# A change to a kernel

A Trainium2 kernel in raw Bass. Each change is traced through the code before it is run; then its result is given, and at the end why.

## The inputs

From the reference program:

~~~python
D_MODEL = 1024
BATCH = 1
SEQ = 512
DEPTH = 4
N_MIXERS = 3
EXPAND = 2
D_INNER = EXPAND * D_MODEL
POOL_WINDOWS = (2, 4, 8, 16)
N_POOL_GROUPS = len(POOL_WINDOWS)
POOL_GROUP = D_INNER // N_POOL_GROUPS
CONV_WIDTH = 3
N_HEADS = 16
QK_NOPE_DIM = 128
QK_ROPE_DIM = 64
V_HEAD_DIM = D_INNER // N_HEADS
Q_LORA_RANK = 384
KV_LORA_RANK = 256
MLA_IN_DIM = Q_LORA_RANK + KV_LORA_RANK + QK_ROPE_DIM + D_INNER
ATTN_SCALE = (QK_NOPE_DIM + QK_ROPE_DIM) ** -0.5
ROPE_BASE = 10000.0
Q_BLOCK = 128
NORM_EPS = 1e-6
MAX_POS_OFFSET = 1024
N_POOL = (DEPTH + 2) // 3
N_CONV = (DEPTH + 1) // 3
N_MLA = DEPTH // 3
DEPTH_2 = 1
HEAD_DIM = 64
SWA_HEADS = 4
SWA_KV_HEADS = 2
SWA_WINDOW = 128
SWA_BLOCK = 128
MOBA_HEADS = 4
MOBA_BLOCK = 256
MOBA_TOPK = 3
MOBA_QCHUNK = 64
DN_HEADS = 4
DN_HEAD_DIM = 128
DN_CONV = 4
DN_CHUNK = 64
D_FF = 2816
FFN_CONV = 3
NEG_INF = -1e30
SWA_Q = SWA_HEADS * HEAD_DIM
SWA_KV = SWA_KV_HEADS * HEAD_DIM
MOBA_W = MOBA_HEADS * HEAD_DIM
def setup_inputs(seed=0):
    out = dict(first_inputs(seed))
    for name, value in second_inputs(seed + 1).items():
        if name != "x":
            out[name + "_2"] = value
    return out
def setup_inputs(seed=0):
    import zlib
    import numpy as np
    out = dict(_drawn_inputs(seed))
    spreads = {}
    factors = {'mla_norm': 8.0,
     'mla_q_norm': 8.0,
     'mla_kv_norm': 8.0,
     'swa_sinks_2': 64.0,
     'ffn_conv_b_2': 3.436}
    for name, (base, spread) in spreads.items():
        noise = np.random.default_rng([zlib.crc32(name.encode()), seed]).standard_normal(out[name].shape)
        drawn = base * np.exp(spread * noise) if base else spread * noise
        out[name] = __import__('jax').numpy.asarray(drawn.astype(out[name].dtype))
    for name, factor in factors.items():
        out[name] = (out[name] * factor).astype(out[name].dtype)
    return out
~~~

## The kernel

This version passes the check below. Parts that the changes do not touch are left out, as marked.

~~~python
import concourse.bass as bass
import concourse.mybir as mybir
from contextlib import ExitStack
F32 = mybir.dt.float32
F32R = mybir.dt.float32r
I32 = mybir.dt.int32
ALU = mybir.AluOpType
ACT = mybir.ActivationFunctionType
AX = mybir.AxisListType
P = 128
S = 512
D = 1024
DI = 2048
DT = D // P
IT = DI // P
# ... lines 16 to 33 left out
RING = 4
BANKS = 4
PHASES = ("pool0", "conv", "mla", "pool1", "mixer", "ffn")
PARAMS = {}
# ... lines 38 to 46 left out
CONSTS = {}
_at = 0
for _name, _n in (("ident", P), ("swap", P), ("causal", P), ("poolfix", 4 * PAD), ("freq", 2), ("phase", 2),
                  ("eps", 1), ("eps2", 1)):
    CONSTS[_name] = _at
    _at += _n
NCONSTS = _at
# ... lines 54 to 93 left out
        self.made = 0
# ... lines 95 to 101 left out
OUT_ORDER = (0, 1, 2, 4, 5, 6, 7, 3)
BIASES = 8
HEADS = range(4)
CHUNKS = S // CHUNK
PAIRS = 2 * CHUNKS
EARLY_OUT = 3
SPARE_BANK = 0
LN2 = 0.6931471805599453
FIRST_Z = "z1"
LAST_Z = "z3"
RESIDUAL_ON_PE = (0, 1, 3, 5, 6)
LOG_AND_EXP = "natural_log_exp_and_others"
def mixer_steps():
    def each(*names):
# ... lines 116 to 125 stand in the diff
        dve += (each(f"e{l + 1}") if l < LEVELS - 1 else []) + each(f"xt{l}")
        act += each(f"yc{l}") + ([("fill", 2 * l - 2), ("fill", 2 * l - 1)] if l <= BIASES // 2 else [])
    pe += [("s", 0)] + each("wh") + each("wt") + each("u") + [("s", 1), ("av", 0), ("av", 1), ("o", 0), ("su", 0), ("av", 2), ("av", 3)]
    act += each("nw") + [("avc", 0), ("avc", 1), ("ex", 0), ("oc", 0), ("avc", 2), ("avc", 3), ("ex", 1)]
    dve += [("mx", 0)] + each("uc") + [("mx", 1), ("st", 0), ("rs", 0)]
    def turned(k):
        pe.append(("t", k))
        act.append(("pc", k))
    def valued(k):
        if k >= 0:
            pe.append(("pv", k))
            act.append(("mc", k))
    for c in range(1, CHUNKS):
        a, b = 2 * c, 2 * c + 1
# ... lines 140 to 162 left out
    dve += [("rs", PAIRS - 1), "scaled"] + each("on")
# ... lines 164 to 184 left out
def program(nc, x_in, stream, params_in, consts_in, consts2_in, pos_in, out, phases):
    ctx = ExitStack()
    with ctx:
        def sb(name, shape, dt=F32, on=ctx):
            return on.enter_context(nc.sbuf_tensor(name, shape, dt))
# ... lines 190 to 192 left out
        consts = sb("consts_sb", [P, NCONSTS])
# ... lines 194 to 198 left out
        late = ExitStack()
# ... lines 200 to 205 left out
        late.close()
        late = ExitStack()
# ... lines 208 to 210 left out
        late.close()
        late = ExitStack()
        v_heads = sb("v_heads", [P, 2, 4, S], F32, late)
        pr = sb("pr", [P, 2, 2, S], F32, late)
        pt = sb("pt", [P, 2, 2, S], F32, late)
        late.close()
        xh = sb("xh", [P, DT, S], F32R)
        xl = sb("xl", [P, DT, S], F32R)
        w_stage = sb("w_stage", [P, RING, S])
        w_hi = sb("w_hi", [P, RING, S], F32R)
        w_lo = sb("w_lo", [P, RING, S], F32R)
        stat_over = ExitStack()
        bias_b = sb("bias_b", [P, 4, S], F32, stat_over)
        stat_over.close()
        stat_over = ExitStack()
# ... lines 226 to 231 stand in the diff
        sq = sb("sq", [P, 2, S])
        ssum = sb("ssum", [P, S])
        cs = sb("cs", [P, S])
        ssum_gain = cs
        prod = sb("prod", [P, S])
        r_final = prod
        spare = ExitStack()
        act_l = sb("act_l", [P, FT, S], F32R, spare)
        act_h = sb("act_h", [P, FT, S], F32R, spare)
        zone = ExitStack()
        upad = sb("upad", [P, 2, PAD + S], F32, zone)
        wsum = sb("wsum", [P, S], F32, zone)
        z4 = sb("z4", [P, 4, S], F32, zone)
        zone.close()
        zone = ExitStack()
# ... lines 247 to 251 left out
        zone.close()
        zone = ExitStack()
# ... lines 254 to 256 left out
        zone.close()
        spare.close()
        over = ExitStack()
# ... lines 260 to 271 left out
        zs = sb("zs", [P, IT, S], F32, over)
        lat_l = sb("lat_l", [P, 5, S], F32R, over)
        q_sin = sb("q_sin", [P, S], F32, over)
        qn = sb("qn", [P, 2, 2, S], F32, over)
        kn = sb("kn", [P, 2, 2, S], F32, over)
        qr = sb("qr", [P, 2, S], F32, over)
        sn = sb("sn", [P, S], F32, over)
        og = sb("og", [P, 2, S], F32, over)
        over.close()
        over = ExitStack()
        mixed = sb("mixed", [P, DT, S], F32, over)
        kb, decay = mixed[:, 0:4, :], mixed[:, 4:8, :]
        zc = sb("zc", [P, 4, S], F32, over)
        qf = sb("qf", [P, 4, S], F32, over)
        a_q = sb("a_q", [P, 2, S], F32, over)
        raw = sb("raw", [P, S], F32, over)
        rows = sb("rows", [P, S], F32, over)
        a_kv = sb("a_kv", [P, 2, S], F32, over)
        b_v = sb("b_v", [P, 2, S], F32, over)
        reset = sb("reset", [P, S], F32, over)
        cy = sb("cy", [P, 2, S], F32, over)
        kf = sb("kf", [P, 4, S], F32, over)
        vf = sb("vf", [P, 4, S], F32, over)
        b_q = sb("b_q", [P, 2, S], F32, over)
        b_k = sb("b_k", [P, 2, S], F32, over)
        xt = sb("xt", [P, 4, 4, CHUNK], F32, over)
        sb("behind_xt", [P, 4, 4, CHUNK], F32, over)
        squares_over = ExitStack()
        squares8 = sb("squares8", [P, 8, S], F32, squares_over)
        squares_over.close()
        vbeta = sb("vbeta", [P, 4, 4, P], F32, over)
        kdec = sb("kdec", [P, 4, 4, P], F32, over)
        state = sb("state", [P, 4, P], F32, over)
        vnew = sb("vnew", [P, S], F32, over)
        consts2 = sb("consts2_sb", [P, NCONSTS2], F32, over)
        cpad = sb("cpad", [P, 4 + S], F32, over)
        cols = sb("cols", [P, 4, 68], F32, over)
        ceg = sb("ceg", [P, 4, 4], F32, over)
        cbe = sb("cbe", [P, 4, 4], F32, over)
        ckd = sb("ckd", [P, 4, 4], F32, over)
        absy = std
        bias_a = cy.rearrange("p a (h k) -> p (a h) k", k=2 * P)
        egl = sb("egl", [P, 4, 8], F32, over)
        soft = sb("soft", [P, 2, 3, 2], F32, over)
        nega = sb("nega", [P, 1], F32, over)
        less_sinks = sb("less_sinks", [P, 4], F32, over)
        over.close()
        proj = ctx.enter_context(nc.psum_tensor("proj", [P, BANKS, S], F32))
        aux = ctx.enter_context(nc.psum_tensor("aux", [P, 4, S], F32))
# ... lines 321 to 327 left out
        slot_free = sem("slot_free")
        taken = sem("taken")
# ... lines 330 to 378 left out
        mix_pe, mix_dve, mix_act = sem("mix_pe"), sem("mix_dve"), sem("mix_act")
        PE_STEP, DVE_STEP, ACT_STEP = (Steps(names) for names in mixer_steps())
# ... lines 381 to 384 left out
        def level(l):
            return consts2[:, l * CHUNK:l * CHUNK + CHUNK].unsqueeze(1).broadcast_to([P, 4, CHUNK])
        def head_bank(h, i):
            return (aux if i == 0 else proj)[:, h, :]
# ... lines 389 to 392 left out
        def lower_of(h):
            return compact(kb[:, h, :])
        def within_of(h):
            return compact(kf[:, h, :])
# ... lines 397 to 418 left out
        def par(name, f):
            at = f + PARAMS[name]
            return params[:, bass.ds(at, 1)]
        def con(name, n=1, at=0):
            return consts[:, CONSTS[name] + at:CONSTS[name] + at + n]
# ... lines 424 to 445 left out
        def stat(kind, qb):
            at = 4 * kind + 2 * (qb % 2)
            return small[:, at:at + 2]
# ... lines 449 to 481 left out
        def _(pool):
            pool.memset(ones[:, :], 1.0).then_inc(stage_free, RING)
            def lo(i, s, first):
                pool.wait_ge(hi_done, i * RING + (first + s + 1))
                at = (first + s) % RING
                pool.tensor_tensor(w_lo[:, at, :], w_stage[:, at, :], w_hi[:, at, :].bitcast(F32),
                                   ALU.subtract).then_inc(stage_free, 1)
# ... lines 489 to 516 left out
            for k in range(PAIRS - 1):
                w = pair_of(k)[3]
                pool.wait_ge(mix_dve, DVE_STEP["rs", k])
# ... lines 520 to 523 left out
                if k % 4 == 3 or k == PAIRS - 2:
                    blk = min(k // 4, 3)
                    pool.wait_ge(mix_act, ACT_STEP["osq", blk])
# ... lines 527 to 530 left out
        def _(pe):
# ... lines 532 to 534 left out
            def products(bank, blocks, rhs, first_wait=None, hold=False):
# ... lines 536 to 540 left out
                for b in range(blocks):
# ... lines 542 to 546 left out
                    cols = slice(b % 4 * P, b % 4 * P + P)
                    hi, lo = rhs(b)
                    pe.matmul(o, w_hi[:, slot, cols], hi, start=(b == 0), stop=False)
                    pe.matmul(o, w_hi[:, slot, cols], lo, start=False, stop=False)
                    mm = pe.matmul(o, w_lo[:, slot, cols], hi, start=False, stop=(b == blocks - 1))
# ... lines 552 to 586 left out
            def stats_with_last_square():
# ... lines 588 to 591 left out
                pe.matmul(aux[:, 0, :], ones[:, :], sq[:, (squares.n - 1) % 2, :], start=False, stop=True).then_inc(stat_done, 1)
            def residual_sums():
                def residual(j):
                    if j >= 3:
                        pe.wait_ge(residual_copied, j - 2)
                    pe.matmul(aux[:, 1 + j % 3, :], con("ident", P), x[:, RESIDUAL_ON_PE[j], :], start=True, stop=False)
                for j in range(3):
                    residual(j)
                for j, f in enumerate(RESIDUAL_ON_PE):
# ... lines 601 to 603 left out
                    pe.matmul(aux[:, 1 + j % 3, :], con("ident", P), y[:, f, :], start=False, stop=True).then_inc(residual_made, 1)
# ... lines 605 to 611 left out
            def latent_attention():
# ... lines 613 to 629 left out
                def up(stationary_blocks, latent, at=0):
# ... lines 631 to 637 left out
                    for b in range(stationary_blocks):
                        cols, k = slice((at + b) * P, (at + b + 1) * P), latent + b
                        pe.matmul(o, w_hi[:, slot, cols], lat_h[:, k, :], start=(b == 0), stop=False)
                        pe.matmul(o, w_hi[:, slot, cols], lat_l[:, k, :], start=False, stop=False)
                        mm = pe.matmul(o, w_lo[:, slot, cols], lat_h[:, k, :], start=False, stop=(b == stationary_blocks - 1))
# ... lines 643 to 685 left out
                def turn(p, qb):
                    for h in (1, 0):
                        pe.wait_ge(probs2_done if h else probs_done, 4 * p + qb + 1)
                        for kb in range(qb + 1):
                            keys = slice(kb * P, kb * P + P)
                            mm = pe.transpose(score_banks(qb, S)[:, h, keys], pr[:, qb % 2, h, keys], con("ident", P))
                    mm.then_inc(turned, 1)
                def values(p, qb):
# ... lines 694 to 700 left out
                    for h in range(2):
                        of_head = slice((2 * (p % 2) + h) * P, (2 * (p % 2) + h) * P + P)
                        for kb in range(qb + 1):
                            mm = pe.matmul(proj[:, h, qb * P:qb * P + P], v_heads[:, p // 2 % 2, kb, of_head],
                                           pt[:, qb % 2, h, kb * P:kb * P + P], start=(kb == 0), stop=(kb == qb))
                    mm.then_inc(pv_done, 1)
                def out_blocks(first, n):
                    o, slot = proj[:, tile.n % BANKS, :], unit.n % RING
                    for b in range(first, first + n):
# ... lines 710 to 713 left out
                        cols = slice(b % 4 * P, b % 4 * P + P)
                        pe.matmul(o, w_hi[:, slot, cols], act_h[:, b, :], start=(b == 0), stop=False)
                        pe.matmul(o, w_hi[:, slot, cols], act_l[:, b, :], start=False, stop=False)
                        mm = pe.matmul(o, w_lo[:, slot, cols], act_h[:, b, :], start=False, stop=(b == IT - 1))
# ... lines 718 to 762 left out
                values(p, 0)
                out_blocks(4, 4)
                scores(p, 3)
                values(p, 1)
                turn(p, 2)
                out_blocks(8, 4)
                values(p, 2)
                turn(p, 3)
                out_blocks(12, 2)
                values(p, 3)
                out_blocks(14, 2)
                tile.up()
                for t in range(DT - 1):
                    products(tile.n % BANKS, IT, of_act)
            def made(ins, name):
# ... lines 778 to 785 stand in the diff
                    if turn:
                        mm = pe.transpose(o, moving(blk), con("ident", P))
                    else:
                        mm = pe.matmul(o, stationary(blk), moving(blk), start=True, stop=True)
                return mm
            def per_chunk(h, b, stationary, moving):
                for blk in range(4):
                    for r in (0, CHUNK):
                        mm = pe.matmul(compact(head_bank(h, b))[r:r + CHUNK, blk, :], stationary(blk, r), moving(blk, r),
                                       start=True, stop=True)
                return mm
            def ident_of(blk, r):
                at = CONSTS["ident"] + r
                return consts[r:r + CHUNK, at:at + CHUNK]
            def chunk_of(ap, h):
# ... lines 801 to 806 left out
            def delta_products():
                for h in HEADS:
                    pe.wait_ge(heads_in, 4 + 2 * (h + 1))
                    made(pe.matmul(head_bank(h, 0), ones[:, :], squares8[:, h, :], start=True, stop=True), ("ssk", h))
                tiles(5)
                for h in HEADS:
                    pe.wait_ge(heads_in, 12 + 2 * (h + 1))
                    pe.wait_ge(mix_act, ACT_STEP["sk", h])
                    made(pe.matmul(head_bank(h, 0), ones[:, :], squares8[:, 4 + h, :], start=True, stop=True), ("ssq", h))
                tiles(1)
                pe.wait_ge(mix_dve, DVE_STEP["g"])
                pe.wait_ge(mix_act, ACT_STEP["sq", 3])
                for blk in range(4):
                    mm = pe.transpose(head_bank(0, 0)[:, blk * 68:blk * 68 + 68], rows[0:68, blk * P:blk * P + P],
                                      consts[0:68, CONSTS["ident"]:CONSTS["ident"] + 68])
                made(mm, "rowt")
# ... lines 823 to 829 stand in the diff
                    pe.wait_ge(mix_dve, DVE_STEP["kb", h])
                    for r in (0, CHUNK):
                        at = CONSTS["ident"] + 32 + h
                        mm = pe.matmul(compact(head_bank(h, 0))[r:r + CHUNK, :, :],
                                       consts[0:64, at:at + 1].broadcast_to([64, CHUNK]),
                                       rows[0:64, :].rearrange("p (b r k) -> p b r k", r=2, k=CHUNK)[:, :, r // CHUNK, :],
                                       start=True, stop=True)
                    made(mm, ("bg", h))
                tiles(1)
                for h in HEADS:
                    pe.wait_ge(mix_act, ACT_STEP["edt", h])
                    made(per_block(h, 0, None, lambda blk: vf[:, h, blk * P:blk * P + P], turn=True), ("vt", h))
                tiles(1)
                for h in HEADS:
                    pe.wait_ge(mix_act, ACT_STEP["vb", h])
                    made(per_block(h, 0, None, lambda blk: kf[:, h, blk * P:blk * P + P], turn=True), ("kt", h))
                tiles(1)
                for h in HEADS:
                    pe.wait_ge(mix_act, ACT_STEP["kd", h])
                    made(per_chunk(h, 0, tokens_of(kf, h), tokens_of(kb, h)), ("g1", h))
                tiles(1)
                for h in HEADS:
                    pe.wait_ge(mix_dve, DVE_STEP["lt", h])
                    made(per_chunk(h, 0, tokens_of(kf, h), tokens_of(qf, h)), ("g2", h))
                tiles(1)
            def inverse():
                for h in HEADS:
                    pe.wait_ge(mix_dve, DVE_STEP["at", h])
# ... lines 858 to 861 left out
                for l in range(1, LEVELS):
                    for h in HEADS:
                        if l == 1:
                            pe.wait_ge(mix_act, ACT_STEP["xc", h])
                            pe.wait_ge(mix_dve, DVE_STEP["qd", h])
                        else:
                            pe.wait_ge(mix_dve, DVE_STEP[f"xt{l - 1}", h])
                        made(per_chunk(h, 1, chunk_of(e_mat, h), chunk_of(x_mat, h)), (f"y{l}", h))
                    for h in HEADS:
                        pe.wait_ge(mix_act, ACT_STEP[f"yc{l}", h])
# ... lines 872 to 876 left out
                for half in range(2):
                    for first in (0, 2):
                        pair = ((first, CHUNK * half), (first + 1, CHUNK - CHUNK * half))
                        for h, r in pair:
                            if half:
                                pe.wait_ge(mix_pe, PE_STEP["wh", first + 1])
                            else:
                                pe.wait_ge(mix_dve, DVE_STEP[f"xt{LEVELS - 1}", h])
                        for blk in range(4):
                            for h, r in pair:
                                mm = pe.matmul(head_bank(h, 0)[:, blk * P + r:blk * P + r + CHUNK],
# ... lines 888 to 891 left out
                for h in HEADS:
                    if h >= 2:
                        pe.wait_ge(mix_act, ACT_STEP["nw", h - 2])
# ... lines 895 to 899 left out
            def attend(k):
                _, qb, first, w = pair_of(k)
                tl = k // 4
                if k == 1:
                    pe.wait_ge(mix_dve, DVE_STEP["uc", 1])
                if k >= 2:
                    pe.wait_ge(mix_act, ACT_STEP["ex", k - 2])
                if k % 2 == 0 and k >= 6:
                    pe.wait_ge(mix_act, ACT_STEP["mc", k - 5])
# ... lines 909 to 914 left out
            def new_values(c):
                r = CHUNK * (c % 2)
                toks = slice(c * CHUNK, c * CHUNK + CHUNK)
                pe.wait_ge(mix_dve, DVE_STEP["st", c - 1])
# ... lines 919 to 922 left out
            def output_and_update(c, last_value):
                blk, r = c // 2, CHUNK * (c % 2)
                toks = slice(c * CHUNK, c * CHUNK + CHUNK)
                if c:
                    pe.wait_ge(mix_act, ACT_STEP["oc", c - 1] if last_value < 0 else
                               max(ACT_STEP["oc", c - 1], ACT_STEP["mc", last_value]))
# ... lines 929 to 931 left out
                    pe.wait_ge(mix_dve, DVE_STEP["vn", c])
                else:
                    pe.wait_ge(mix_dve, DVE_STEP["uc", 3])
# ... lines 935 to 945 left out
            def turn_values_in(blk):
                if blk < 2:
                    pe.wait_ge(mix_act, ACT_STEP["nw", 2 + blk])
                else:
                    pe.wait_ge(mix_act, ACT_STEP["avc", blk - 2])
                for i, v in enumerate((a_kv[:, 1, :], b_v[:, 0, :], b_v[:, 1, :])):
                    mm = pe.transpose(aux[:, 2 + blk % 2, i * P:i * P + P], v[:, blk * P:blk * P + P], con("ident", P))
                made(mm, ("av", blk))
            def turn(k):
                w = pair_of(k)[3]
                pe.wait_ge(mix_act, ACT_STEP["pc", k - 1] if k else ACT_STEP["avc", 3])
                if k < PAIRS - 1:
                    pe.wait_ge(pair_scaled, k + 1)
                else:
                    pe.wait_ge(mix_dve, DVE_STEP["scaled"])
                for t in range(2):
                    for kb_ in range(w // P):
                        mm = pe.transpose(aux[:, 2 + t, kb_ * P:kb_ * P + P],
                                          probs[:, k % 3, t, kb_ * P:kb_ * P + P], con("ident", P))
                made(mm, ("t", k))
            def values(k, outputs_read):
# ... lines 967 to 969 left out
                if among_scores(k):
                    pe.wait_ge(mix_act, max(ACT_STEP["pc", k], ACT_STEP["ex", k + 3]))
                else:
                    pe.wait_ge(mix_act, max(ACT_STEP["pc", k], ACT_STEP["oc", outputs_read]))
                    if k:
                        pe.wait_ge(mix_act, ACT_STEP["mc", k - 2 if among_scores(k - 1) else k - 1])
                for kb_ in range(w // P):
                    for t, head in enumerate(pair_heads(tl)):
                        at = 64 * t if tl < 2 else P + 64 * head
                        mm = pe.matmul(values_bank(k)[64 * t:64 * t + 64, :],
                                       v_tok[:, first // P + kb_, at // P, at % P:at % P + 64],
# ... lines 981 to 983 left out
            def output_sums(blk):
                pe.wait_ge(mix_act, ACT_STEP["osq", blk] if blk < 2 else max(ACT_STEP["osq", blk], ACT_STEP["nl", blk - 2]))
                made(pe.matmul(norm_bank(blk), ones[:, :], squares_of(blk), start=True, stop=True), ("ns", blk))
            def hybrid_mixer():
# ... lines 988 to 1006 left out
                pe.wait_ge(mix_act, max(ACT_STEP["ex", PAIRS - 2], ACT_STEP["mc", PAIRS - 5]))
                pe.wait_ge(mix_dve, DVE_STEP["vn", CHUNKS - 1])
                output_sums(0)
                output_sums(1)
                pe.wait_ge(mix_act, ACT_STEP["ex", PAIRS - 1])
# ... lines 1012 to 1026 left out
                pe.wait_ge(mix_act, ACT_STEP["nl", 2])
# ... lines 1028 to 1030 left out
            def out_products(k):
                pe.wait_ge(al_done, al.n + k + 1)
                hi, lo = of_mixed(k)
                for t in range(TOGETHER):
# ... lines 1035 to 1037 left out
                    o, slot, cols = proj[:, (tile.n + t) % BANKS, :], unit.n % RING, slice(b % 4 * P, b % 4 * P + P)
                    pe.matmul(o, w_hi[:, slot, cols], hi, start=(k == 0), stop=False)
                    pe.matmul(o, w_hi[:, slot, cols], lo, start=False, stop=False)
                    mm = pe.matmul(o, w_lo[:, slot, cols], hi, start=False, stop=(k == DT - 1))
# ... lines 1042 to 1044 left out
            def together(tiles_of, first_wait, ks):
                pe.wait_ge(taken, tile.now(TOGETHER))
                for k in range(ks):
                    first_wait(k)
                    hi, lo = tiles_of(k)
                    for t in range(TOGETHER):
# ... lines 1051 to 1053 left out
                        o, slot, cols = proj[:, (tile.n + t) % BANKS, :], unit.n % RING, slice(b % 4 * P, b % 4 * P + P)
                        pe.matmul(o, w_hi[:, slot, cols], hi, start=(k == 0), stop=False)
                        pe.matmul(o, w_hi[:, slot, cols], lo, start=False, stop=False)
                        mm = pe.matmul(o, w_lo[:, slot, cols], hi, start=False, stop=(k == ks - 1))
# ... lines 1058 to 1097 left out
        def _(act):
# ... lines 1099 to 1101 left out
            def his(n):
                for _ in range(n):
# ... lines 1104 to 1110 left out
                    act.activation(w_hi[:, u % RING, :], w_stage[:, u % RING, :], ACT.Copy).then_inc(hi_done, 1)
                    unit.up()
            def square(of, gain=1.0):
                if sqs.n > 1:
                    act.wait_ge(ssum_done, sqs.now() - 1)
                act.activation(sq[:, sqs.n % 2, :], of, ACT.Square, scale=gain).then_inc(sq_done, 1)
# ... lines 1117 to 1183 left out
            def operand(slot, wait, value):
                act.wait_ge(wait, value)
                act.activation(act_h[:, slot, :], prod[:, :], ACT.Copy).then_inc(ah_done, 1)
            def latent_attention():
# ... lines 1188 to 1206 left out
                for t in range(IT):
# ... lines 1208 to 1210 left out
                    act.activation(zs[:, t, :], zs[:, t, :], ACT.Silu).then_inc(silu_done, 1)
# ... lines 1212 to 1216 left out
                    if t == 14:
                        act.wait_ge(k_rot_done, 1)
                        act.activation(k_rope_h[:, :], k_rot[:, :], ACT.Copy).then_inc(k_rope_hi, 1)
                assert unit.n == attention_unit + 4
                v_tiles = iter([j for j, (kind, _, _) in enumerate(UP_TILES) if kind == "v"])
                def take_v(quad, blk):
                    j = next(v_tiles)
                    up_ready(act, j, attention_unit)
                    act.activation(v_heads[:, quad % 2, blk, :], up_bank(j), ACT.Copy).then_inc(v_taken, 1)
# ... lines 1226 to 1234 left out
                def copy_turned(p, qb):
# ... lines 1236 to 1239 left out
                    act.activation(pt[:, qb % 2, :, 0:w], score_banks(qb, w), ACT.Copy).then_inc(pt_done, 1)
                def rope_hi(p):
                    act.wait_ge(up_taken, 6 * p + 5)
                    for h in range(2):
                        half = slice(64 * h, 64 * h + 64)
                        act.activation(q_rope[half, h, :], qr[half, p % 2, :], ACT.Copy).then_inc(q_rope_hi, 1)
                def heads_hi(p):
                    for h in range(2):
                        act.wait_ge(og_done, 2 * p + h + 1)
                        act.activation(act_h[:, 2 * p + h, :], og[:, h, :], ACT.Copy).then_inc(ah_done, 1)
# ... lines 1250 to 1283 left out
            def hybrid_mixer():
                act.dma_start(consts2[:, :], consts2_in).then_inc(consts2_loaded, 16)
                ins, convs = Count(), Count()
                def made(i, name):
                    i.then_inc(mix_act, 1)
                    act.wait_ge(mix_act, ACT_STEP.next(name))
                made(act.activation(nega[32:36, :], params[32:36, PARAMS["a_log"]:PARAMS["a_log"] + 1], ACT.Exp), "nega")
                made(act.activation(nega[32:36, :], nega[32:36, :], ACT.Copy, scale=-1.0), "minus")
# ... lines 1292 to 1299 left out
                def front_tile(i):
                    kind, h = FRONT[i][0], int(FRONT[i][1]) if FRONT[i] != "ba" else 0
                    if kind == "z":
                        act.wait_ge(taken, tile.now() - 1 + BANKS)
                        made(act.activation(zc[:, h, :], zc[:, h, :], ACT.Silu), ("zs", h))
                    elif kind == "v":
                        conv_tile(vf[:, h, :])
                    elif kind == "k":
                        conv_tile(kf[:, h, :], squares8[:, h, :])
                    elif kind == "q":
                        conv_tile(qf[:, h, :], squares8[:, 4 + h, :])
                for i in range(len(FRONT)):
                    his(FIRST_HIS[i] if i < len(FIRST_HIS) else 2)
                    tile.up()
                    if i:
                        front_tile(i - 1)
                tile.up()
                front_tile(len(FRONT) - 1)
                tile.n -= 1
                def his_of(tiles):
                    his(2 * tiles)
                    tile.up(tiles)
                act.wait_ge(mix_dve, DVE_STEP["ydt"])
                made(act.activation(raw[0:4, :], raw[0:4, :], ACT.Tanh, scale=0.5), "tanh")
                made(act.activation(absy[32:36, :], absy[32:36, :], ACT.Tanh, scale=0.5), "e1")
# ... lines 1325 to 1330 stand in the diff
                his_of(1)
# ... lines 1332 to 1337 stand in the diff
                act.wait_ge(mix_dve, DVE_STEP["cols"])
                made(act.activation(ceg[:, :, :], cols[:, :, 32:36], ACT.Exp), "cexp")
                for h in HEADS:
                    made(act.activation(squares8[:, 4 + h, :], squares8[:, 4 + h, :], ACT.Exp, scale=-0.5), ("rq", h))
                his_of(1)
                act.wait_ge(mix_dve, DVE_STEP["cd"])
                made(act.activation(ckd[:, :, :], ckd[:, :, :], ACT.Exp), "ckd")
                his_of(1)
                for h in HEADS:
                    act.wait_ge(mix_dve, DVE_STEP["dt", h])
                    made(act.activation(decay_of(h), decay_of(h), ACT.Exp), ("edt", h))
                his_of(1)
                for h in HEADS:
                    act.wait_ge(mix_pe, PE_STEP["vt", h])
                    for blk in range(4):
                        ins = act.activation(vbeta[:, h, blk, :], head_bank(h, 0)[:, blk * P:blk * P + P], ACT.Copy,
                                             scale=cols[:, blk, h:h + 1])
                    made(ins, ("vb", h))
                his_of(1)
                for h in HEADS:
                    act.wait_ge(mix_dve, DVE_STEP["kbe", h])
                    for blk in range(4):
                        ins = act.activation(kdec[:, h, blk, :], head_bank(h, 0)[:, blk * P:blk * P + P], ACT.Copy,
                                             scale=ckd[:, blk, h:h + 1])
                    made(ins, ("kd", h))
                his_of(3)
                for h in HEADS:
                    act.wait_ge(mix_pe, PE_STEP["x1", h])
                    made(act.activation(x_mat[:, h, :, :], compact(head_bank(h, 0)), ACT.Copy), ("xc", h))
                for h in HEADS:
                    act.wait_ge(mix_pe, PE_STEP["bg2", h])
                    made(act.activation(egl[:, h, :], head_bank(h, 1)[:, CHUNK - 1::CHUNK], ACT.Exp), ("egl", h))
                    made(act.activation(eg[:, h, :, :], blocks_of(head_bank(h, 1)), ACT.Exp), ("eg", h))
                for l in range(1, LEVELS):
                    for h in HEADS:
                        act.wait_ge(mix_pe, PE_STEP[f"y{l}", h])
                        made(act.activation(y_mat[:, h, :, :], compact(head_bank(h, 1)), ACT.Copy), (f"yc{l}", h))
                    if l == 1:
                        act.wait_ge(consts2_loaded, 16)
                        act.wait_ge(mix_dve, DVE_STEP["e1", 3])
                    for i in range(2 * l - 2, 2 * l) if l <= BIASES // 2 else ():
# ... lines 1379 to 1382 left out
                        made(act.activation(to, dist, ACT.Copy, scale=-slope), ("fill", i))
                for h in HEADS:
                    act.wait_ge(mix_pe, PE_STEP["wt", h])
                    made(act.activation(vf[:, h, :], head_bank(h, 0), ACT.Copy, scale=-1.0), ("nw", h))
                def values_in(blk):
                    act.wait_ge(mix_pe, PE_STEP["av", blk])
                    made(act.activation(v_tok[:, blk, :, :], blocks_of(aux[:, 2 + blk % 2, 0:3 * P]), ACT.Copy), ("avc", blk))
                def exponentials(k):
                    tl, w = k // 4, pair_of(k)[3]
                    act.wait_ge(mix_dve, DVE_STEP["mx", k])
# ... lines 1393 to 1403 left out
                def turned(k):
                    w = pair_of(k)[3]
                    act.wait_ge(mix_pe, PE_STEP["t", k])
                    made(act.activation(probs_t[:, k % 2, :, 0:w], aux[:, 2:4, 0:w], ACT.Copy), ("pc", k))
                def outputs_in(c):
                    act.wait_ge(mix_pe, PE_STEP["o", c])
                    made(act.activation(mixed[:, 4:8, c * CHUNK:c * CHUNK + CHUNK],
                                        aux[:, 1, 0:4 * CHUNK].rearrange("p (h k) -> p h k", k=CHUNK), ACT.Copy), ("oc", c))
                def valued(k):
# ... lines 1413 to 1416 left out
                    made(act.activation(mixed[:, tl, qb * P:qb * P + P], values_bank(k), ACT.Copy), ("mc", k))
                    if qb == 3 and tl < 3:
                        hi_of_mixed(tl)
                def hi_of_mixed(k):
                    act.activation(act_h[:, k, :], mixed[:, k, :], ACT.Copy).then_inc(ah_done, 1)
# ... lines 1422 to 1457 left out
                act.wait_ge(mix_dve, DVE_STEP["on", 3])
# ... lines 1459 to 1469 left out
            for f in range(DT):
# ... lines 1471 to 1474 left out
                if f == 4:
                    act.dma_start(params[:, DT:], params_in[:, DT:]).then_inc(consts_loaded, 16)
                    act.dma_start(consts[:, :], consts_in).then_inc(consts_loaded, 16)
# ... lines 1478 to 1483 left out
            for n, ph in enumerate(phases):
# ... lines 1485 to 1525 left out
                if ph == "ffn":
                    def gated(f, ahead_of_gate=2, ahead_of_product=2):
                        his(ahead_of_gate)
                        for t, at in enumerate((f, f + FT)):
                            act.wait_ge(taken, tile.up() + BANKS)
                            act.activation(yg[:, t, :], gpad[:, t, 0:S], ACT.Identity, bias=par("ffn_conv_b", at),
                                           scale=par("ffn_conv_w", at)).then_inc(tap_done, 1)
# ... lines 1533 to 1545 left out
                    for j, f in enumerate(RESIDUAL_ON_PE):
                        act.wait_ge(residual_made, j + 1)
                        act.activation(x[:, f, :], aux[:, 1 + j % 3, :], ACT.Copy).then_inc(residual_copied, 1)
        @block.vector
        def _(dve):
# ... lines 1551 to 1562 left out
            def add_square(total=ssum):
                dve.wait_ge(sq_done, sqs.up())
                dve.tensor_tensor(total[:, :], total[:, :], sq[:, (sqs.n - 1) % 2, :], ALU.add).then_inc(ssum_done, 1)
# ... lines 1566 to 1572 left out
            def operand_lo(f, gain, twice=False):
                dve.wait_ge(xh_done, hs.up())
                dve.scalar_tensor_tensor(xl[:, f, :], x[:, f, :], gain_both[:, bass.ds(f, 1)] if twice else par(gain, f),
                                         xh[:, f, :].bitcast(F32), ALU.mult, ALU.subtract).then_inc(xl_done, 1)
# ... lines 1577 to 1646 left out
            def rest(slot):
                als.up()
                dve.wait_ge(ah_done, als.now())
                dve.tensor_tensor(act_l[:, slot, :], prod[:, :], act_h[:, slot, :].bitcast(F32),
                                  ALU.subtract).then_inc(al_done, 1)
# ... lines 1652 to 1665 left out
            def latent_attention():
                for t in range(5):
# ... lines 1668 to 1670 left out
                    if t == 3:
                        dve.tensor_copy(total[:, :], sq[:, (sqs.n - 1) % 2, :]).then_inc(ssum_done, 1)
                    else:
                        dve.tensor_tensor(total[:, :], total[:, :], sq[:, (sqs.n - 1) % 2, :], ALU.add).then_inc(ssum_done, 1)
# ... lines 1675 to 1687 left out
                for f in range(5):
                    gain_f = par("q_norm", f) if f < 3 else par("kv_norm", f - 3)
                    dve.wait_ge(lath_done, f + 1)
                    dve.scalar_tensor_tensor(lat_l[:, f, :], lat[:, f, :], gain_f, lat_h[:, f, :].bitcast(F32),
                                             ALU.mult, ALU.subtract).then_inc(lat_done, 1)
                for t in range(IT):
                    take(dve.tensor_tensor(zs[:, t, :], bank(2), rstd[:, :], ALU.mult))
# ... lines 1695 to 1705 left out
                    if t == 15:
                        dve.wait_ge(k_rope_hi, 1)
                        dve.tensor_tensor(k_rope_l[:, :], k_rot[:, :], k_rope_h[:, :].bitcast(F32),
                                          ALU.subtract).then_inc(k_rope_lo, 1)
# ... lines 1710 to 1726 left out
                def rope_lo(p):
                    dve.wait_ge(q_rope_hi, 2 * p + 2)
                    for h in range(2):
                        mine, other = slice(64 * h, 64 * h + 64), slice(64 - 64 * h, 128 - 64 * h)
                        dve.tensor_tensor(q_rope[other, h, :], qr[mine, p % 2, :], q_rope[mine, h, :].bitcast(F32),
                                          ALU.subtract).then_inc(q_rope_lo, 1)
                def take_k(p, h):
                    took(dve.tensor_copy(kn[:, p % 2, h, :], next_up()))
                def row_max(p, qb):
# ... lines 1736 to 1738 left out
                    link(dve.tensor_tensor(diagonal, diagonal, con("causal", P).unsqueeze(1).broadcast_to([P, 2, P]), ALU.add))
# ... lines 1740 to 1750 left out
                def gated_heads(p):
                    dve.wait_ge(pv_done, 4 * p + 4)
                    for h in range(2):
                        dve.tensor_tensor(og[:, h, :], proj[:, h, :], zs[:, 2 * p + h, :], ALU.mult).then_inc(og_done, 1)
                    dve.wait_ge(og_done, 2 * p + 2)
                def heads_lo(p):
                    for h in range(2):
                        als.up()
                        dve.wait_ge(ah_done, als.now())
                        dve.tensor_tensor(act_l[:, 2 * p + h, :], og[:, h, :], act_h[:, 2 * p + h, :].bitcast(F32),
                                          ALU.subtract).then_inc(al_done, 1)
# ... lines 1762 to 1800 left out
            def hybrid_mixer():
# ... lines 1802 to 1817 left out
                def made(ins, name):
                    ins.then_inc(mix_dve, 1)
                    dve.wait_ge(mix_dve, DVE_STEP.next(name))
# ... lines 1821 to 1823 left out
                for name in FRONT:
                    if name == "ba":
# ... lines 1826 to 1828 left out
                        made(dve.scalar_tensor_tensor(absy[32:36, :], raw[32:36, :], -1.0, raw[32:36, :], ALU.mult, ALU.max), "ydt")
                        link(dve.tensor_scalar(less_sinks[:, :], params[:, PARAMS["sinks"]:PARAMS["sinks"] + 4], -1.0, None,
                                               ALU.mult))
                    elif name[0] == "z":
# ... lines 1833 to 1837 left out
                        if name == FIRST_Z:
                            link(dve.memset(rows[:, :], 0.0))
# ... lines 1840 to 1848 left out
                def normed(to, h, lengths, name, step):
                    dve.wait_ge(mix_act, ACT_STEP[step, h])
# ... lines 1851 to 1853 left out
                        made(dve.tensor_tensor(to[:, h, :], to[:, h, :], lengths, ALU.mult), (name, h))
                def norm_key(h):
                    normed(kf, h, squares8[:, h, :], "kf", "rk")
                def norm_query(h):
                    normed(qf, h, squares8[:, 4 + h, :], "qf", "rq")
                take_tile()
                dve.wait_ge(mix_act, ACT_STEP["tanh"])
                made(dve.tensor_scalar(rows[0:4, :], raw[0:4, :], 0.5, 0.5, ALU.mult, ALU.add), "beta")
                for f in range(4, DT):
                    scaled_x(f)
                dve.wait_ge(mix_act, ACT_STEP["ln"])
                link(dve.scalar_tensor_tensor(raw[32:36, :], raw[32:36, :], 0.0, absy[32:36, :], ALU.max, ALU.subtract))
                link(dve.tensor_scalar(raw[32:36, :], raw[32:36, :], LN2, nega[32:36, :], ALU.add, ALU.mult))
                link(dve.tensor_tensor_scan(rows[32:36, :], reset[32:36, :], raw[32:36, :], 0.0, ALU.mult, ALU.add))
# ... lines 1868 to 1873 stand in the diff
                norm_key(0)
                norm_key(1)
                take_tile()
                norm_key(2)
                norm_key(3)
                dve.wait_ge(mix_act, ACT_STEP["cexp"])
                link(dve.tensor_tensor(cbe[:, :, :], cols[:, :, 0:4], ceg[:, :, :], ALU.mult))
                made(dve.tensor_tensor(ckd[:, :, :], cols[:, :, 64:68], cols[:, :, 32:36], ALU.subtract), "cd")
                for h in HEADS:
                    dve.wait_ge(mix_pe, PE_STEP["bb", h])
                    made(dve.tensor_tensor(kb[:, h, :], kf[:, h, :], head_bank(h, 0), ALU.mult), ("kb", h))
                take_tile()
                norm_query(0)
                norm_query(1)
                dve.wait_ge(consts2_loaded, 16)
                mask_t = consts2[:, CONSTS2["mask_t"]:CONSTS2["mask_t"] + CHUNK].unsqueeze(1).broadcast_to([P, 4, CHUNK])
                ident_c = consts2[:, CONSTS2["ident_c"]:CONSTS2["ident_c"] + CHUNK].unsqueeze(1).broadcast_to([P, 4, CHUNK])
                for h in HEADS:
                    dve.wait_ge(mix_pe, PE_STEP["bg", h])
                    link(dve.tensor_tensor(decay_of(h), compact(head_bank(h, 0)),
                                           cols[:, :, 32 + h:33 + h].broadcast_to([P, 4, CHUNK]), ALU.subtract))
# ... lines 1895 to 1899 left out
                for h in HEADS:
                    dve.wait_ge(mix_pe, PE_STEP["kt", h])
                    for blk in range(4):
                        ins = dve.tensor_scalar(vf[:, h, blk * P:blk * P + P], head_bank(h, 0)[:, blk * P:blk * P + P],
# ... lines 1904 to 1906 left out
                for h in HEADS:
                    dve.wait_ge(mix_pe, PE_STEP["g1", h])
                    made(dve.tensor_tensor(lower_of(h), compact(head_bank(h, 0)), decay_of(h), ALU.mult), ("lt", h))
# ... lines 1910 to 1912 left out
                for h in HEADS:
                    dve.wait_ge(mix_pe, PE_STEP["g2", h])
                    made(dve.tensor_tensor(within_of(h), compact(head_bank(h, 0)), decay_of(h), ALU.mult), ("at", h))
                take_tile()
                for h in HEADS:
                    made(dve.tensor_tensor(e_mat[:, h, :, :], lower_of(h), level(1), ALU.mult), ("e1", h))
                for h in HEADS:
                    dve.wait_ge(mix_act, ACT_STEP["eg", h])
                    made(dve.tensor_tensor(blocks_of(qf[:, h, :]), blocks_of(qf[:, h, :]), eg[:, h, :, :], ALU.mult), ("qd", h))
                for l in range(1, LEVELS):
# ... lines 1923 to 1926 left out
                    for h in HEADS:
                        dve.wait_ge(mix_pe, PE_STEP[f"p{l}", h])
                        if l < LEVELS - 1:
                            link(dve.tensor_tensor(x_mat[:, h, :, :], x_mat[:, h, :, :], compact(head_bank(h, 1)),
                                                   ALU.subtract))
                        made(dve.tensor_tensor(xt[:, h, :, :], xt[:, h, :, :], compact(head_bank(h, 0)),
                                               ALU.subtract), (f"xt{l}", h))
                dve.wait_ge(std_done, stds.n)
                def scale_of(k):
                    sums = soft[:, k % 2, 1, :]
                    dve.wait_ge(mix_act, ACT_STEP["ex", k])
# ... lines 1938 to 1949 left out
                def lo_of_mixed(k):
                    als.up()
                    dve.wait_ge(ah_done, als.now())
                    dve.tensor_tensor(act_l[:, k, :], mixed[:, k, :], act_h[:, k, :].bitcast(F32),
                                      ALU.subtract).then_inc(al_done, 1)
                dve.wait_ge(mix_act, ACT_STEP["fill", BIASES - 1])
# ... lines 1956 to 1991 left out
                for blk in range(4):
                    toks = slice(blk * P, blk * P + P)
                    dve.wait_ge(mix_act, ACT_STEP["nr", blk])
# ... lines 1995 to 2011 left out
            for n, ph in enumerate(phases):
# ... lines 2013 to 2016 left out
                if ph.startswith("pool"):
                    link(dve.memset(upad[:, :, 0:PAD], 0.0))
                    for g, w in enumerate(WINDOWS):
                        for t in range(4):
                            u = upad[:, t % 2, :]
                            take(dve.tensor_tensor(u[:, PAD:PAD + S], bank(2), rstd[:, :], ALU.mult))
                            link(dve.tensor_tensor_scan(wsum[:, :], u[:, PAD:PAD + S], u[:, PAD - w:PAD - w + S],
                                                        0.0, ALU.add, ALU.subtract))
                            link(dve.tensor_tensor(wsum[:, 0:PAD], wsum[:, 0:PAD], con("poolfix", PAD, PAD * g),
                                                   ALU.mult))
                            dve.scalar_tensor_tensor(prod[:, :], wsum[:, :], 1.0 / w, u[:, PAD:PAD + S],
                                                     ALU.mult, ALU.subtract).then_inc(prod_done, 1)
# ... lines 2029 to 2096 left out
def weight_blocks(a, phase):
    import numpy as np
    out = []
    def tile(w, cols, pad=None):
        ks = w.shape[0] // P
        for k in range(ks):
            out.append(w[k * P:(k + 1) * P, cols:cols + P])
# ... lines 2104 to 2187 left out
def pack(a, phases):
# ... lines 2189 to 2194 left out
    def put(name, v, at=0):
        v = np.asarray(v).reshape(-1, P).T
        params[:, PARAMS[name] + at:PARAMS[name] + at + v.shape[1]] = v
# ... lines 2198 to 2208 left out
    consts = np.zeros((P, NCONSTS), np.float32)
    p, c = np.arange(P)[:, None], np.arange(P)[None, :]
    consts[:, CONSTS["ident"]:CONSTS["ident"] + P] = p == c
    consts[:, CONSTS["swap"]:CONSTS["swap"] + P] = (p // 64 == c // 64) & (p % 64 == (c + 32) % 64)
    consts[:, CONSTS["causal"]:CONSTS["causal"] + P] = np.where(c <= p, 0.0, -1e30)
    for g, w in enumerate(WINDOWS):
        t = np.arange(PAD)
        consts[:, CONSTS["poolfix"] + g * PAD:CONSTS["poolfix"] + (g + 1) * PAD] = w / np.minimum(t + 1, w)
# ... lines 2217 to 2219 left out
    consts[:, CONSTS["freq"]], consts[:, CONSTS["phase"]] = inv, np.float32(np.pi / 2)
    consts[:, CONSTS["freq"] + 1] = np.where(i % 64 < 32, inv, -inv)
    consts[:, CONSTS["eps"]] = EPS
    consts[:, CONSTS["eps2"]] = EPS * EPS
# ... lines 2224 to 2234 left out
    return {
        "consts2": c2,
        "x": np.ascontiguousarray(a["x"].reshape(S, DT, P).transpose(2, 1, 0)),
        "stream": stream, "params": params, "consts": consts,
        "pos": np.ascontiguousarray(np.broadcast_to(a["positions"].reshape(1, S), (P, S))),
    }
def kernel(**inputs):
# ... lines 2242 to 2250 left out
    program(nc, aps["x"], aps["stream"], aps["params"], aps["consts"], aps["consts2"], aps["pos"], out, PHASES)
    r = run_bass_kernel_spmd(nc, [arrays], core_ids=[0])
    return np.ascontiguousarray(r.results[0]["out"].transpose(2, 1, 0)).reshape(1, S, D)
~~~

## The check

Each version is built for the chip and then run in the instruction-level simulator with its race detector on. The run must end, and the outputs must be finite and agree with the reference within bounds. A version can fail by a data race, a semaphore race, a deadlock, NaN or inf, wrong values, a read of memory that it has not written, or a refusal by the build. The simulator fills memory that was never written with NaN and refuses most reads of bytes that still belong to an earlier tile. The race detector takes semaphore waits and drains, with what follows from them, as order. Queue order serves between TensorE's matmuls and transposes, except in the row-tile case below; on another engine it does not order a compute instruction's write after an earlier compute instruction's read, whatever the distance. It also counts as data races, when nothing orders them, two engines on one PSUM bank and 32-partition quadrant, reads included; two matmuls from different row tiles of one tiling mode into one bank and quadrant; and two Pool instructions in which different Q7 cores both read or both write the same 16 partitions, the cores being counted from each operand's start partition. A wait on an engine's compute instruction covers its earlier compute instructions. Most reads of SBUF or PSUM bytes last written under another tensor's name are refused, padding included.

## Change 1, to the kernel above

~~~diff
--- before.py
+++ after.py
@@ -116,10 +116,10 @@
         return [(n, h) for h in HEADS for n in names]
     pe = each("ssk") + each("ssq") + ["rowt"] + each("bb") + each("bg") + each("vt") + each("kt") + each("g1") + each("g2")
     pe += each("x1") + each("bg2")
-    dve = ["ydt", "beta", "g", "cols"] + each("kf") + ["cd"] + each("kb")
+    dve = ["ydt", "beta", "g", "rl", "cols"] + each("kf") + ["cd"] + each("kb")
     dve += [("qf", 0), ("qf", 1)] + each("dt") + [("qf", 2), ("qf", 3)] + each("kbe") + each("lt", "xt0") + each("at")
     dve += each("e1") + each("qd")
-    act = ["nega", "minus"] + each("zs") + ["tanh", "e1", "ln"] + each("sk") + each("sq") + each("rk") + ["cexp"] + each("rq") + ["ckd"]
+    act = ["nega", "minus"] + each("zs") + ["tanh", "e1", "ln"] + [("hot", 0), ("hot", 1)] + each("sk") + each("sq") + ["rh"] + each("rk") + ["cexp"] + each("rq") + ["ckd"]
     act += each("edt") + each("vb") + each("kd") + each("xc") + each("egl", "eg")
     for l in range(1, LEVELS):
         pe += each(f"y{l}") + each(f"p{l}")
@@ -226,6 +226,11 @@
         q_rope = sb("q_rope", [P, 2, S], F32R, stat_over)
         k_rope_h = sb("k_rope_h", [P, S], F32R, stat_over)
         k_rope_l = sb("k_rope_l", [P, S], F32R, stat_over)
+        stat_over.close()
+        stat_over = ExitStack()
+        hot = sb("hot", [P, 2, 4, P], F32R, stat_over)
+        rows_h = sb("rows_h", [P, S], F32R, stat_over)
+        rows_l = sb("rows_l", [P, S], F32R, stat_over)
         stat_over.close()
         rstd = sb("rstd", [P, S])
         std = sb("std", [P, S])
@@ -778,8 +783,9 @@
                 ins.then_inc(mix_pe, 1)
                 PE_STEP.next(name)
             def spread_row(h, b, row):
-                return pe.matmul(head_bank(h, b), consts[0:64, CONSTS["ident"] + row:CONSTS["ident"] + row + 1]
-                                 .broadcast_to([64, P]), rows[0:64, :], start=True, stop=True)
+                one = hot[0:64, row // 32, row % 32, :]
+                pe.matmul(head_bank(h, b), one, rows_h[0:64, :], start=True, stop=False)
+                return pe.matmul(head_bank(h, b), one, rows_l[0:64, :], start=False, stop=True)
             def per_block(h, b, stationary, moving, turn=False):
                 for blk in range(4):
                     o = blocks_of(head_bank(h, b))[:, blk, :]
@@ -823,7 +829,8 @@
                 tiles(1)
                 for h in HEADS:
                     if h == 0:
-                        pe.wait_ge(mix_dve, DVE_STEP["cols"])
+                        pe.wait_ge(mix_act, ACT_STEP["hot", 1])
+                        pe.wait_ge(mix_dve, max(DVE_STEP["rl"], DVE_STEP["cols"]))
                     made(spread_row(h, 0, h), ("bb", h))
                 tiles(1)
                 for h in HEADS:
@@ -1325,6 +1332,10 @@
                 his_of(1)
                 act.preload_act_table_set(LOG_AND_EXP)
                 made(act.activation(absy[32:36, :], absy[32:36, :], ACT.Ln, bias=ones[32:36, 0:1]), "ln")
+                for i in range(2):
+                    at = CONSTS["ident"] + 32 * i
+                    made(act.activation(hot[0:64, i, :, :], consts[0:64, at:at + 4].unsqueeze(2).broadcast_to([64, 4, P]), ACT.Copy),
+                         ("hot", i))
                 for h in HEADS:
                     act.wait_ge(mix_pe, PE_STEP["ssk", h])
                     made(act.activation(squares8[:, h, :], head_bank(h, 0), ACT.Ln, bias=con("eps")), ("sk", h))
@@ -1332,6 +1343,8 @@
                 for h in HEADS:
                     act.wait_ge(mix_pe, PE_STEP["ssq", h])
                     made(act.activation(squares8[:, 4 + h, :], head_bank(h, 0), ACT.Ln, bias=con("eps")), ("sq", h))
+                act.wait_ge(mix_dve, DVE_STEP["g"])
+                made(act.activation(rows_h[0:64, :], rows[0:64, :], ACT.Copy), "rh")
                 for h in HEADS:
                     made(act.activation(squares8[:, h, :], squares8[:, h, :], ACT.Exp, scale=-0.5), ("rk", h))
                 his_of(1)
@@ -1868,6 +1881,8 @@
                 made(dve.tensor_copy(rows[64:68, :].rearrange("p (c k) -> p c k", k=CHUNK),
                                      rows[32:36, CHUNK - 1::CHUNK].unsqueeze(2).broadcast_to([4, CHUNKS, CHUNK])), "g")
                 take_tile()
+                dve.wait_ge(mix_act, ACT_STEP["rh"])
+                made(dve.tensor_tensor(rows_l[0:64, :], rows[0:64, :], rows_h[0:64, :].bitcast(F32), ALU.subtract), "rl")
                 take_tile()
                 dve.wait_ge(mix_pe, PE_STEP["rowt"])
                 made(dve.tensor_copy(cols[:, :, :], head_bank(0, 0)[:, 0:4 * 68].rearrange("p (b k) -> p b k", k=68)), "cols")
~~~

### Trace

1. Hunks, in order.
 - Step lists: "rl" goes into the DVE list between "g" and "cols". ("hot", 0), ("hot", 1) go after "ln" in the ACT list, and "rh" goes between the sq and rk entries.
 - Allocation: a third overlay in `stat_over` holds `hot` [P,2,4,128], `rows_h` [P,512] and `rows_l` [P,512], all F32R.
 - `spread_row`: one fp32 matmul becomes two F32R matmuls into the same `head_bank(h, b)`.
 - PE wait before ("bb", 0): `mix_act` hot 1, and `mix_dve` max(rl, cols).
 - ACT: two Copies into `hot` after "ln".
 - ACT: wait "g", then Copy `rows` to `rows_h`.
 - DVE: wait "rh", then subtract into `rows_l`.

2. Space. `hot` takes 2*4*128*4 = 4096 bytes per partition, and `rows_h` and `rows_l` take 2048 each, 8192 in all. `bias_b` takes 4*512*4 = 8192, and `q_rope` with `k_rope_h` and `k_rope_l` takes 4096+2048+2048 = 8192. The overlay's maximum is unchanged, so `rstd` keeps its address.

3. Step numbering. On ACT and DVE, `made` increments and then waits on `STEP.next(name)`, so issue order must match the lists.
 - ACT issues tanh, e1, ln, hot 0, hot 1, sk 0..3, sq 0..3, rh, rk 0..3. The list reads the same.
 - DVE issues ydt, beta, g, rl, cols. The list reads the same.
 - The PE list is unchanged. `spread_row` returns only its second matmul, so each ("bb", h) still gives one increment.

 All other thresholds are looked up by name and move together.

4. Contents of `hot`. For i = 0, `at` is ident+0; for i = 1 it is ident+32. So hot[p, i, j, m] = ident[p, 32*i + j].
 - `spread_row(h, 0, h)` with h = 0: row//32 = 0 and row%32 = 0 select column 0. With h = 3 they select hot[:, 0, 3, :], a one at partition 3. These are the beta rows.
 - A row of 32+h selects hot[:, 1, h, :], a one at partition 32+h, the cumulative decay.
 - Could the "bg2" call use a row whose remainder exceeds 3? Its call line is left out. Its results go through `ACT.Exp` into `egl` and `eg`, which fits rows 32..35, where the printed scan writes. No printed line contradicts this.

5. Legality of the `hot` copies. The input is [64,4] unsqueezed to [64,4,1] and broadcast to [64,4,128], a step of 0 on a later dim. The output is hot[0:64, i, :, :], also [64,4,128]. Both start at partition 0 in SBUF. Copy is in every table set by the Trainium skill (ScalarE activation LUTs), so the preceding `preload_act_table_set(LOG_AND_EXP)` stays valid for the later Ln and Exp.

6. Legality of the matmuls. The stationary operand is [64,128] F32R with unit step. The moving operand is rows_h[0:64] or rows_l[0:64], 64 by 512 F32R. The output is [128,512] fp32, exactly one bank. `hot`, `rows_h` and `rows_l` are all written through F32R outputs, by ACT, ACT and DVE, so no F32R matmul reads bytes produced as plain fp32. `w_hi` and `act_h` go through the same kinds of producer. Both matmuls use partitions 0..63, hence one row tile, and they are in queue order.

7. Accumulation. The first matmul has start=True, stop=False; the second has start=False, stop=True. The Trainium skill's PSUM page says the first clears the bits over the bank and quadrants and sets them for its output, so the second adds everywhere. No other group opens in that bank between the two adjacent instructions. The sum is 1*(hi) + 1*(rows-hi).

8. Values. Is the split precise enough? `rows_h` is the rounded value. `rows_l` is the remainder from the actual `rows_h` bits and is itself rounded once, so the error is second order. `hot` holds exact ones and zeros. The "bg" spread still reads fp32 `rows`. A tiny mismatch between `eg` and `decay` is far below anything the exponentials amplify, and no faulty value follows.

9. Unwritten bytes. `rows` gets `memset(rows[:, :], 0.0)` at FIRST_Z, then rows[0:4] from "beta", rows[32:36] from the scan, and rows[64:68] in "g". Rows 4..31 and 36..63 are zero, so the one-hot products add 0*0. `rows_h` and `rows_l` are written on 0:64, and PE reads only 0:64. `hot` is written on 0:64 for both i, and partitions 64..127 are never read.

10. Ordering of the reads. ACT reads `rows` after waiting on "g", which follows the beta, scan and memset writes on DVE. DVE reads `rows_h` after waiting on "rh". PE reads `hot` after waiting on hot 1, and ACT's wait covers hot 0. It reads `rows_l` after rl, and reads `rows_h` through rl's own wait on rh. The "bg2" reads come later in the PE queue, so the same waits cover them.

11. Overwrite by `bias_b`. Does a bias fill land on `hot` while "bg2" still reads it? The fills for l = 1 come after the loop of ACT waits for PE_STEP["y1", h], h = 0..3. The PE list puts x1 and bg2 before every y1, so by then all `spread_row` matmuls are complete. DVE's only read and write here ("rl") precede PE's wait on it, so they are ordered before the fills as well. `bias_b` is fully superseded in that order.

12. Overwrite of the earlier tenants. `q_rope` and `k_rope_*` were last used in the mla phase. A whole pool phase follows, and before `hot` ACT waits on DVE_STEP["ydt"], which depends on mixer projections that PE issued after its mla matmuls. DVE's rope writes are earlier in the same chain. That orders the new writes.

13. Deadlock. ACT at rh waits on g. DVE's g needs "ln", which precedes rh on ACT, plus `scaled_x` and a take whose tile PE makes without needing rh.
 - DVE then takes a tile and waits on rh. rh comes after sq 3, which needs ssq 3. PE reaches ssq after `tiles(5)`.
 - Could those five tiles need the take behind rl? Previously the next DVE stop was the wait on rowt, itself behind ssq, sq 3 and g. Only one `take_tile` now moves from before that stop to behind rh.
 - The printed list has three takes between FRONT and cols and, by matching counts, three post-FRONT tiles on PE before rowt. The take moved is for the tile PE issues just before rowt. PE needs it freed only four banks later.
 - rowt waits on g and sq 3, not on rl. PE's bb waits on rl and cols. ACT's rk and `his_of(1)` follow rh and, of DVE's steps, wait only for g. No cycle closes.

14. PSUM banks. bb 0 writes aux bank 0 after cols has read it: max(rl, cols) is cols. Banks 1..3 were last read by sq 1..3, and PE waited for ("sq", 3) before rowt. The extra matmul in each bank comes before that bank's `made`, so DVE's kb reads start after both.

15. Weighing. No fault was found. The riskiest new access is the reuse of the `bias_b` bytes by `hot` until "bg2". ACT's wait on `PE_STEP[f"y{l}", h]` with l = 1 closes it. The remaining doubt is in the left-out "bg2" call and tile counts. The forecast is a pass.

Verdict before the run: it passes the check (chance of passing: 88 in 100).

### Result

The version failed with a data race.

~~~text
RaceCondition: Single-core race (core 0)
WRITE(hot) without proper synchronization with prior op READ(rstd) which is DVE instruction #971, but this WRITE is only synchronized with DVE instructions through #970.
Prior Instruction I-13149 : DVE TensorScalarPtr wait:S[slot_free]>=546 out=[dt.float32@a_q_set:[[1024, 128], [1, 512]]] in=[dt.float32@proj_set+1536:[[2048, 128], [1, 512]], 0.125, dt.float32@rstd_set:[[512, 128], [1, 512]]] op0=AluOpType.mult reverse0=False op1=AluOpType.mult reverse1=False apply_transpose=False is_tensor_scalar_addr=False is_scalar_tensor_tensor=True is_tensor_tensor_scan=False negate_second_output=False  update:S[taken]++1
Current Instruction I-9676 : ACT Activation wait:S[mix_act]>=9 out=[dt.float32r@hot_set:[[1024, 64], [1, 512]]] in=[dt.float32@consts_sb_set:[[454, 64], [1, 4], [0, 128]], 0, 1, 0] func=ActivationFunctionType.Copy  update:S[mix_act]++1
~~~

## Trying a fix

The message sets ACT's write of `hot` (I-9676, `mix_act` >= 9, the wait after "ln") against DVE instruction #971, which takes a projection into `a_q` and reads `rstd`; ACT is synchronized only through #970. Since `stat_over.close()` frees its space, `rstd` (2048 bytes), `std` (2048) and `sq` (4096) lie under the overlay. The added `hot` line therefore puts half 0 on `rstd` and half 1 on `std`, which is `absy`, still read after "ln". Step 2 missed this.

Takes need `rstd` after that point while "bb" still needs half 0 of `hot`, so waiting cannot serve. `hot` needs 4096 separate bytes: `behind_xt` has that size and no Python name. A filler must keep `rows_h` and `rows_l` on `sq`, likely finished once `rstd` exists.

~~~diff
--- before.py
+++ after.py
@@ -229,5 +229,5 @@
         stat_over.close()
         stat_over = ExitStack()
-        hot = sb("hot", [P, 2, 4, P], F32R, stat_over)
+        sb("before_rows", [P, 2, S], F32, stat_over)
         rows_h = sb("rows_h", [P, S], F32R, stat_over)
         rows_l = sb("rows_l", [P, S], F32R, stat_over)
@@ -301,5 +301,5 @@
         b_k = sb("b_k", [P, 2, S], F32, over)
         xt = sb("xt", [P, 4, 4, CHUNK], F32, over)
-        sb("behind_xt", [P, 4, 4, CHUNK], F32, over)
+        hot = sb("hot", [P, 2, 4, P], F32R, over)
         squares_over = ExitStack()
         squares8 = sb("squares8", [P, 8, S], F32, squares_over)
~~~

`hot` leaves both `rstd` and `absy`, and the filler holds the row halves on `sq`. Sizes stay equal: 4096 for 4096 in each overlay, so no later address moves. The risks are a left-out line that relies on the `behind_xt` bytes and an access to `sq` during the mixer. ACT's waits on "ydt" and "g" likely order the earlier tenants of both places, so a pass is expected. Chance of passing: 77 in 100.

The patched version passed the check.

The run confirms that the reported race is gone and that no second fault shows in the check; the patched version was not run on a chip. The patch cures the fault by moving bytes and adds no wait. It gives up the spare bytes of `behind_xt` and keeps the whole change. That those bytes and `sq` are free, and that later takes read `rstd`, were guesses at left-out lines. Neither hunk was tested alone.

## Why change 1 failed

An `ExitStack` that is closed reserves nothing: in the code, the next allocations take its bytes again. A tensor in such an overlay may be written only when the earlier reads and writes of the tensors on the same bytes are ordered before the write, and no value that they hold is still to be read.

`bias_b` on the same bytes was safe before the change because its fills wait for `DVE_STEP["e1", 3]`, after the last printed `take_tile()`.

A chip would be exposed too. Engines run independently by the Trainium skill's overview, so a read of `rstd` after the write would see ones and zeros on partitions 0 to 63 (not run).

The trace in hindsight. Step 2 went wrong: "The overlay's maximum is unchanged, so `rstd` keeps its address." The address is indeed unchanged, but the step treated the closed stacks as a region reserved ahead of `rstd`. Its sum of 8192 was right, but it was never laid against `rstd`, `std` and `sq`.

Steps 11 and 12 therefore checked only `bias_b` and the rope tensors as neighbours, and step 12's conclusion, "That orders the new writes.", is false for `hot`. Step 10 ordered the accesses to `rows` and the new names but not those to `rstd`, `std` and `sq`. Step 15 named the wrong access as riskiest. With the bytes laid out, the printed `absy = std` and its read by DVE after "ln" would have shown a conflict with half 1 of `hot` before the run.

Step 13's claim that PE needs the moved take only "four banks later" was not derived from any line, though the patched version ran without a deadlock.

To carry over. When a tensor is added to an `ExitStack` that closes before further allocations, lay out in bytes every tensor that shares its space, those allocated after the close and aliases such as `absy` included. Require that their earlier reads and writes are ordered before the new write, that no value they hold is still needed, and that their next writes are ordered after the new tensor's last read.
